# A change to a kernel

A Trainium2 kernel in raw Bass for eight cores. Each change is traced through the code before it is run; then its result is given, and at the end why.

## The reference

~~~python
import jax, jax.numpy as jnp
from jax import lax
import numpy as np
D_MODEL = 2048
BATCH = 4
SEQ = 2048
DEPTH = 1
CHUNK = 64
PLE_DIM = 256
EPS = 1e-6
MIX_A = D_MODEL // 2
CONV_GROUPS = 8
CONV_WIDTH = 3
MIX_B = D_MODEL // 2
GLA_HEADS = 4
GLA_DK_TOTAL = MIX_B // 2
GLA_DK = GLA_DK_TOTAL // GLA_HEADS
GLA_DV = MIX_B // GLA_HEADS
GLA_GATE_RANK = 16
GLA_TAU = 16.0
D_FF = ((8 * D_MODEL // 3 + 255) // 256) * 256
IN_SPLITS = (MIX_A, MIX_A, MIX_A,
             GLA_DK_TOTAL, GLA_DK_TOTAL, MIX_B, MIX_B, GLA_GATE_RANK,
             D_MODEL, D_MODEL)
IN_COLS = sum(IN_SPLITS)
kernel_name = "hybrid_shortconv_gla_gated_merge_block"
def rms_norm(x, gain):
    xf = x.astype(jnp.float32)
    y = xf * lax.rsqrt(jnp.mean(xf * xf, axis=-1, keepdims=True) + EPS)
    return (y * gain.astype(jnp.float32)).astype(x.dtype)
def short_conv_branch(u_x, u_b, u_c, conv_w, w_out):
    u = u_c * u_x
    y = lax.conv_general_dilated(
        u, conv_w[:, None, :].astype(u.dtype), window_strides=(1,),
        padding=[(CONV_WIDTH - 1, 0)],
        dimension_numbers=('NWC', 'WIO', 'NWC'),
        feature_group_count=MIX_A)
    return (u_b * y) @ w_out
def gla_branch(q, k, v, og, a_lr, w_alpha_up, b_alpha_up, head_gain, w_out):
    out_dtype = v.dtype
    bsz, seq = q.shape[0], q.shape[1]
    n = seq // CHUNK
    f32 = jnp.float32
    z = a_lr.astype(f32) @ w_alpha_up.astype(f32) + b_alpha_up.astype(f32)
    log_a = jax.nn.log_sigmoid(z) / GLA_TAU
    shp_k = (bsz, n, CHUNK, GLA_HEADS, GLA_DK)
    q = q.astype(f32).reshape(shp_k) * (GLA_DK ** -0.5)
    k = k.astype(f32).reshape(shp_k)
    v = v.astype(f32).reshape(bsz, n, CHUNK, GLA_HEADS, GLA_DV)
    b = jnp.cumsum(log_a.reshape(shp_k), axis=2)
    b_last = b[:, :, -1:]
    mid = b[:, :, CHUNK // 2:CHUNK // 2 + 1]
    a_fwd = jnp.einsum('bnthd,bnshd->bnhts', q * jnp.exp(b - mid), k * jnp.exp(mid - b))
    a_rev = jnp.einsum('bnthd,bnshd->bnhts', q * jnp.exp(mid - b), k * jnp.exp(b - mid))
    lower = jnp.tril(jnp.ones((CHUNK, CHUNK), dtype=bool))
    att = jnp.where(lower, a_fwd, a_rev)
    o_intra = jnp.einsum('bnhts,bnshv->bnthv', att, v)
    u_c = jnp.einsum('bnshd,bnshv->bnhdv', k * jnp.exp(b_last - b), v)
    decay = jnp.exp(b_last[:, :, 0])
    def step(state, inp):
        dec, upd = inp
        return dec[..., None] * state + upd, state
    s0 = jnp.zeros((bsz, GLA_HEADS, GLA_DK, GLA_DV), f32)
    _, s_in = lax.scan(step, s0, (jnp.moveaxis(decay, 1, 0), jnp.moveaxis(u_c, 1, 0)))
    s_in = jnp.moveaxis(s_in, 0, 1)
    o_inter = jnp.einsum('bnthd,bnhdv->bnthv', q * jnp.exp(b), s_in)
    o = (o_intra + o_inter).reshape(bsz, seq, GLA_HEADS, GLA_DV)
    o = o * lax.rsqrt(jnp.mean(o * o, axis=-1, keepdims=True) + EPS) * head_gain.astype(f32)
    o = o.reshape(bsz, seq, MIX_B) * jax.nn.silu(og.astype(f32))
    return o.astype(out_dtype) @ w_out
def setup_inputs(seed: int = 0) -> dict:
    key = jax.random.key(seed)
    ks = jax.random.split(key, 24)
    f32 = jnp.float32
    def nrm(k, shape, scale):
        return jax.random.normal(k, shape, f32) * scale
    def gain(k, dim):
        return 1.0 + 0.05 * jax.random.normal(k, (DEPTH, dim), f32)
    return {
        "x": nrm(ks[0], (BATCH, SEQ, D_MODEL), 1.0),
        "p": nrm(ks[1], (DEPTH, BATCH, SEQ, PLE_DIM), 1.0),
        "w_in": nrm(ks[2], (DEPTH, D_MODEL, IN_COLS), D_MODEL ** -0.5),
        "conv_w": nrm(ks[3], (DEPTH, CONV_WIDTH, MIX_A), CONV_WIDTH ** -0.5),
        "w_a_out": nrm(ks[4], (DEPTH, MIX_A, D_MODEL), MIX_A ** -0.5),
        "w_alpha_up": nrm(ks[5], (DEPTH, GLA_GATE_RANK, GLA_DK_TOTAL), GLA_GATE_RANK ** -0.5),
        "b_alpha_up": nrm(ks[6], (DEPTH, GLA_DK_TOTAL), 0.1),
        "gla_head_gain": gain(ks[7], GLA_DV),
        "w_b_out": nrm(ks[8], (DEPTH, MIX_B, D_MODEL), MIX_B ** -0.5),
        "w_mix_out": nrm(ks[9], (DEPTH, D_MODEL, D_MODEL), D_MODEL ** -0.5),
        "g_pre_mix": gain(ks[10], D_MODEL),
        "g_post_mix": gain(ks[11], D_MODEL),
        "g_pre_ffn": gain(ks[12], D_MODEL),
        "g_post_ffn": gain(ks[13], D_MODEL),
        "w_ff_gate": nrm(ks[14], (DEPTH, D_MODEL, D_FF), D_MODEL ** -0.5),
        "w_ff_up": nrm(ks[15], (DEPTH, D_MODEL, D_FF), D_MODEL ** -0.5),
        "w_ff_down": nrm(ks[16], (DEPTH, D_FF, D_MODEL), D_FF ** -0.5),
        "g_pre_ple": gain(ks[17], D_MODEL),
        "g_post_ple": gain(ks[18], D_MODEL),
        "w_ple_gate": nrm(ks[19], (DEPTH, D_MODEL, D_MODEL), D_MODEL ** -0.5),
        "w_ple_proj": nrm(ks[20], (DEPTH, PLE_DIM, D_MODEL), PLE_DIM ** -0.5),
    }
def reference(x, p, w_in, conv_w, w_a_out, w_alpha_up, b_alpha_up, gla_head_gain,
              w_b_out, w_mix_out, g_pre_mix, g_post_mix, g_pre_ffn, g_post_ffn,
              w_ff_gate, w_ff_up, w_ff_down, g_pre_ple, g_post_ple,
              w_ple_gate, w_ple_proj):
    split_idx = [int(c) for c in np.cumsum(IN_SPLITS)[:-1]]
    for i in range(DEPTH):
        h = rms_norm(x, g_pre_mix[i])
        proj = h @ w_in[i]
        (a_x, a_b, a_c, q, k, v, og, a_lr, gate_a, gate_b) = jnp.split(proj, split_idx, axis=-1)
        y_a = short_conv_branch(a_x, a_b, a_c, conv_w[i], w_a_out[i])
        y_b = gla_branch(q, k, v, og, a_lr, w_alpha_up[i], b_alpha_up[i],
                         gla_head_gain[i], w_b_out[i])
        mix = jax.nn.sigmoid(gate_a) * y_a + jax.nn.sigmoid(gate_b) * y_b
        x = x + rms_norm(mix @ w_mix_out[i], g_post_mix[i])
        h = rms_norm(x, g_pre_ffn[i])
        f = (jax.nn.silu(h @ w_ff_gate[i]) * (h @ w_ff_up[i])) @ w_ff_down[i]
        x = x + rms_norm(f, g_post_ffn[i])
        h = rms_norm(x, g_pre_ple[i])
        e = jax.nn.sigmoid(h @ w_ple_gate[i]) * (p[i] @ w_ple_proj[i])
        x = x + rms_norm(e, g_post_ple[i])
    return x
~~~

## The kernel

This version passes the check below. Parts that the changes do not touch are left out, as marked.

~~~python
import numpy as np
from contextlib import ExitStack
import ml_dtypes
import concourse.bass as bass
import concourse.mybir as mybir
from concourse.bass_utils import run_bass_kernel_spmd
F32 = mybir.dt.float32
BF16 = mybir.dt.bfloat16
AF = mybir.ActivationFunctionType
ALU = mybir.AluOpType
D = 2048
DFF = 5632
NTOK = 1024
# ... lines 14 to 17 left out
RING = 36864
# ... lines 19 to 24 left out
    def __init__(self, name, base=None):
        self.name = name
        self.w = {}
        self.r = {}
        self.base = dict(base) if base else {}
# ... lines 30 to 34 left out
class Eng:
    def __init__(self, name, sem):
        self.name = name
        self.sem = sem
        self.count = 0
        self.waited = {}
        self.prog = []
class Prog:
    def __init__(self, nc):
        self.nc = nc
        self.semcount = {}
        self.engs = {
            "pe": Eng("pe", "c_pe"),
            "act": Eng("act", "c_act"),
            "dve": Eng("dve", "c_dve"),
            "sp": Eng("sp", None),
            "pool": Eng("pool", None),
        }
        self.semnames = ["c_pe", "c_act", "c_dve"]
# ... lines 54 to 62 left out
    def _needs(self, E, reads, writes, partw):
# ... lines 64 to 74 left out
        for s, v in need.items():
            if E.name == "pe" and s == "c_pe":
                continue
            if E.waited.get(s, 0) < v:
                waits.append((s, v))
# ... lines 80 to 91 left out
    def emit(self, en, fn, reads=(), writes=(), partw=(), inc=True):
        E = self.engs[en]
        reads, writes, partw = self._flat(reads), self._flat(writes), self._flat(partw)
# ... lines 95 to 99 left out
        waits = self._needs(E, reads, writes, partw)
# ... lines 101 to 108 left out
        E.prog.append((waits, fn, incs))
        self._mark(ev, reads, writes, partw)
    def dma(self, en, sem, fn, reads=(), writes=(), partw=()):
        E = self.engs[en]
        if sem not in self.semcount:
            self.semcount[sem] = 0
            self.semnames.append(sem)
        reads, writes, partw = self._flat(reads), self._flat(writes), self._flat(partw)
        waits = self._needs(E, reads, writes, partw)
        self.semcount[sem] += 16
        ev = (sem, self.semcount[sem])
        E.prog.append((waits, fn, [(sem, 16)]))
        self._mark(ev, reads, writes, partw)
    def final_wait(self, en, sems):
        E = self.engs[en]
        waits = [(s, self.semcount[s]) for s in sems if self.semcount.get(s, 0) > 0]
        E.prog.append((waits, None, []))
    def replay(self):
        nc = self.nc
        with ExitStack() as st:
            H = {}
            for s in self.semnames:
                H[s] = st.enter_context(nc.semaphore(s))
# ... lines 132 to 147 left out
class Region:
    def __init__(self, lo, hi, ap, base):
        self.lo, self.hi, self.ap, self.base = lo, hi, ap, base
        self.bufs = []
    def buf(self, name):
        b = Buf(name, self.base)
        self.bufs.append(b)
        return b
class Mem:
    def __init__(self, nc, nbytes):
        self.t = nc.alloc_sbuf_tensor("arena", [128, nbytes // 4], F32)
        self.free = [(0, nbytes)]
        self.past = []
    def view(self, lo, nbytes, dt, pat=None, **kw):
        v = self.t[:, lo // 4:(lo + nbytes) // 4]
        if dt != F32:
            v = v.bitcast(dt)
        return v.rearrange(pat, **kw) if pat is not None else v
    def events(self, lo, hi):
        base = {}
        for a, b, bufs in self.past:
            if a < hi and lo < b:
                for x in bufs:
                    merge(base, x.all_events())
        return base
    def take(self, nbytes, dt=F32, pat=None, top=False, **kw):
        need = (nbytes + 63) // 64 * 64
        holes = sorted(self.free, reverse=top)
        for a, b in holes:
            if b - a >= need:
                lo = b - need if top else a
                self.free.remove((a, b))
                if lo > a:
                    self.free.append((a, lo))
                if lo + need < b:
# ... lines 183 to 188 stand in the diff
            self.free.append((r.lo, r.hi))
        merged = []
        for a, b in sorted(self.free):
            if merged and merged[-1][1] == a:
                merged[-1] = (merged[-1][0], b)
            else:
                merged.append((a, b))
        self.free = merged
def build_program():
    nc = bass.Bass("TRN2", target_bir_lowering=False)
    P = Prog(nc)
    def din(name, shape, dt=F32):
        return nc.dram_tensor(name, list(shape), dt, kind="ExternalInput").ap()
    x_d = din("x", [NTOK, D])
    xp_d = din("xp", [NTOK, D])
    p_d = din("p", [NTOK, 256])
# ... lines 205 to 211 left out
    w_mix = din("w_mix", [4, 128, 8192])
    w_ffu = din("w_ffu", [44, 128, 4096])
    w_fd = din("w_fd", [4, 128, 44 * 512])
    w_ple = din("w_ple", [4, 128, 9216])
    gcol_d = din("gcol", [128, 48])
    gpost_d = din("gpost", [3, D])
    convw_d = din("convw", [128, 24])
    waug_d = din("waug", [33, 512])
    hg_d = din("hg", [1, 256])
    ident_d = din("ident", [128, 128], BF16)
    mfr_d = din("mfr", [128, 256], BF16)
# ... lines 223 to 230 stand in the diff
        def __init__(self, which):
            self.which = which
            self.n = 0
        def next(self):
            i = self.which[self.n % len(self.which)]
            self.n += 1
            return banks[i], bankbufs[i]
    every = Banks(list(range(8)))
    dense = Banks([0, 1, 2, 3])
    little = Banks([4, 5, 6, 7])
# ... lines 241 to 252 stand in the diff
    hstat = const(8 * 4 * 4, F32, "p (a b) -> p a b", a=8)
    nbt = const(64, F32)
# ... lines 255 to 261 stand in the diff
    hstb = [Buf(f"hst{i}") for i in range(8)]
    nbb = [Buf(f"nb{h}") for h in range(4)]
    uhb = Buf("uh")
    hThb = Buf("hTh")
    ring = {"at": 0, "n": 0, "live": []}
    wsems = [Buf(f"wsem{j}") for j in range(6)]
    def wload(src):
        n = src.shape[-1]
        nbytes = (n * 2 + 63) // 64 * 64
        if ring["at"] + nbytes > RING:
            ring["at"] = 0
        lo, hi = ring["at"], ring["at"] + nbytes
# ... lines 274 to 281 left out
        buf = Buf("w", base)
        ring["live"] = kept + [(lo, hi, buf)]
        flat = M.view(ring_lo + lo, n * 2, BF16)
        j = ring["n"] % len(wsems)
        ring["n"] += 1
        P.dma("pool", f"w{j}", lambda e: e.dma_start(out=flat, in_=src, max_dma_last_dim=8192), writes=[buf, wsems[j]])
        return flat, buf
    def wfixed(region, name, src):
        b = region.buf(name)
        P.dma("pool", f"wf_{name}", lambda e: e.dma_start(out=region.ap, in_=src, max_dma_last_dim=8192), writes=[b])
        return b
    def k3(flat, k):
        return flat.rearrange("p (k c) -> p k c", k=k)
    def act(out, in_, func, reads, writes=(), partw=(), **kw):
        P.emit("act", lambda e: e.activation(out=out, in_=in_, func=func, **kw), reads=reads, writes=writes, partw=partw)
    def tt(out, in0, in1, op, reads, writes=(), partw=()):
        P.emit("dve", lambda e: e.tensor_tensor(out=out, in0=in0, in1=in1, op=op), reads=reads, writes=writes, partw=partw)
    def stt(out, in0, scalar, in1, op0, op1, reads, writes=(), partw=()):
        P.emit("dve", lambda e: e.scalar_tensor_tensor(out=out, in0=in0, scalar=scalar, in1=in1, op0=op0, op1=op1), reads=reads, writes=writes, partw=partw)
    def mm(out_ap, bb, pairs, reads, first=True, start=True, stop=True):
        n = len(pairs)
        for j, (l, r) in enumerate(pairs):
            P.emit("pe", lambda e, l=l, r=r, j=j: e.matmul(out_ap, lhsT=l, rhs=r, start=(start and j == 0), stop=(stop and j == n - 1)),
                   reads=reads if j == 0 else (), writes=[bb] if (j == 0 and first) else (),
                   partw=[bb] if (j == 0 and not first) else (), inc=(j == n - 1))
    def transposes(bk, bb, ins, reads):
        ptv = bk[:, :].bitcast(BF16)
        n = len(ins)
        for j, a in enumerate(ins):
            P.emit("pe", lambda e, j=j, a=a: e.transpose(out=ptv[:, j * 128:(j + 1) * 128], in_=a, identity=ident),
                   reads=list(reads) + [cb] if j == 0 else (), writes=[bb] if j == 0 else (), inc=(j == n - 1))
        return ptv
    def rstd_ops(st, sb, n):
        act(st[:, 1:2], st[:, 0:1], AF.Ln, [sb], [sb], scale=1.0 / n, bias=EPS)
        act(st[:, 2:3], st[:, 1:2], AF.Exp, [sb], [sb], scale=-0.5)
    for dst, src in [(ident, ident_d), (gcol, gcol_d.rearrange("p (a b) -> p a b", a=3)),
                     (mfr, mfr_d.rearrange("p (a b) -> p a b", a=2)),
                     (convw, convw_d.rearrange("p (a b) -> p a b", a=8)),
                     (waug[0:33, :], waug_d), (cmask, cm_d)]:
# ... lines 321 to 324 left out
    class Stage:
        def __init__(self, name, n, nbytes, dt):
            self.regs = [M.take(nbytes, dt) for _ in range(n)]
            self.bufs = [r.buf(f"{name}{j}") for j, r in enumerate(self.regs)]
            self.name = name
            self.n = 0
        def next(self):
            j = self.n % len(self.regs)
            self.n += 1
            return j, self.regs[j].ap, self.bufs[j]
        def drop(self):
            M.drop(*self.regs)
    def load_tile(stage, src, row, reads=()):
        j, ap, b = stage.next()
        P.dma("sp", f"ld_{stage.name}{j}", lambda e: e.dma_start(out=ap, in_=src[row:row + 128, :]), reads=reads, writes=[b])
        return ap, b
    def norm_stat(i, x, xbuf, xn, xnb):
        act(xn, x, AF.Square, [xbuf], [xnb, stb[i]], accum_out=stats[:, i, 0:1])
        rstd_ops(stats[:, i, :], stb[i], D)
    def norm_xn(i, x, xbuf, xn, xnb):
        P.emit("dve", lambda e: e.tensor_scalar(out=xn, in0=x, scalar1=stats[:, i, 2:3], scalar2=None, op0=ALU.mult),
               reads=[xbuf, stb[i]], writes=[xnb])
    def norm_tp(pool, xn, xnb):
        out = []
        for half in range(2):
            bk, bb = pool.next()
            ptv = transposes(bk, bb, [xn[:, (half * 8 + j) * 128:(half * 8 + j + 1) * 128] for j in range(8)], [xnb])
            out.append((ptv, bb, half))
        return out
    def norm_ev(tps, gi, hT, hTb):
# ... lines 355 to 366 stand in the diff
    augb = [aug_r.buf("aug0"), aug_r.buf("aug1")]
    kdp_r = M.take(8192, BF16, "p (i c) -> p i c", i=8)
    kdp = kdp_r.ap
    kdpb = [kdp_r.buf(f"kdp{i}") for i in range(8)]
    aug = aug_r.ap
    order = [4, 5, 6, 7, 0, 1, 2, 3]
    xin = {}
    def p_load(i):
        xin[i] = load_tile(xst, xp_d, i * 128)
# ... lines 376 to 405 left out
        bk, bb = dense.next()
# ... lines 407 to 409 left out
        bk, bb = pool.next()
        mm(bk[:, :], bb, [(waug[0:33, h * 128:(h + 1) * 128], aug[0:33, half * 512:(half + 1) * 512])], [augb[half], cb])
        act(sp, bk[:, :], AF.Exp, [bb], [spb], scale=-1.0)
        act(sp, sp, AF.Ln, [spb], [spb], bias=1.0)
# ... lines 414 to 420 left out
    def prefix_half(half, n0, between):
# ... lines 422 to 433 left out
        def flip(h):
            bk, bb = little.next()
            kdT = kdT_r[h % 2].ap
            ptv = transposes(bk, bb, [kdT[:, i * 128:(i + 1) * 128] for i in range(4)], [kdTb[h % 2]])
            act(kdp[:, half * 4:half * 4 + 4, h * 128:(h + 1) * 128], ptv[:, 0:512].rearrange("p (i t) -> p i t", i=4), AF.Copy,
                [bb], partw=kdpb[half * 4:half * 4 + 4])
# ... lines 440 to 466 left out
    def o_load(i):
        own[i] = [load_tile(xst, x_d, i * 128)]
    def o_prep(i):
        _, xn, xnb = xn_own.next()
        own[i] += [(xn, xnb)]
        norm_stat(i, *own[i][0], xn, xnb)
        norm_xn(i, *own[i][0], xn, xnb)
    for i in range(3):
# ... lines 475 to 481 stand in the diff
    GT = GT_r.ap
    GTb = GT_r.buf("GT")
    o_prep(0)
    for c in range(16):
        bk, bb = dense.next()
        mm(bk[:, :], bb, [(xnp[i].ap[:, c * 128:(c + 1) * 128], kdp[:, i, :]) for i in order],
           [[xnpb[i] for i in order], [kdpb[i] for i in order]])
        act(GT[:, c, :], bk[:, :], AF.Copy, [bb], partw=[GTb], scale=gcol[:, 0, c:c + 1])
        if c % 2 == 1:
# ... lines 491 to 493 left out
            norm_ev(norm_tp(little, *own[i][1]), 0, hT[:, :, i * 128:(i + 1) * 128], hTb[i])
            if i + 3 < 8:
                o_load(i + 3)
    M.drop(*xnp, kdp_r, *ep_r, *kdT_r)
    xn_own.drop()
    xst.drop()
    wq_r = M.take(16384, BF16)
    wqb = wfixed(wq_r, "wq", w_q)
    wq = k3(wq_r.ap, 16)
# ... lines 503 to 509 stand in the diff
    kdb = [[r.buf(f"kd{j}{h}") for h in range(2)] for j, r in enumerate(kd_r)]
    v_r = [M.take(4096, BF16, "p (i c) -> p i c", i=4) for _ in range(2)]
    vb = [[r.buf(f"v{j}{i}") for i in range(4)] for j, r in enumerate(v_r)]
    SO_r = [M.take(2048, F32) for _ in range(4)]
    SOb = [r.buf(f"so{j}") for j, r in enumerate(SO_r)]
    QK_r = [[M.take(1024, BF16) for _ in range(6)] for _ in range(3)]
    QKb = [[r.buf(f"qk{j}{n}") for n, r in enumerate(rs)] for j, rs in enumerate(QK_r)]
    E_r = [M.take(2048, F32) for _ in range(4)]
    Eb_ = [r.buf(f"E{j}") for j, r in enumerate(E_r)]
    kT_r = [M.take(1024, BF16) for _ in range(2)]
    kTb = [r.buf(f"kT{j}") for j, r in enumerate(kT_r)]
    sbf_r = [M.take(512, BF16) for _ in range(6)]
    sbfb = [r.buf(f"sbf{j}") for j, r in enumerate(sbf_r)]
    ubt_r = [M.take(1024, BF16) for _ in range(4)]
    ubtb = [r.buf(f"ubt{j}") for j, r in enumerate(ubt_r)]
    atm_r = [M.take(512, BF16, "p (a b) -> p a b", a=2) for _ in range(2)]
    atmb = [r.buf(f"atm{j}") for j, r in enumerate(atm_r)]
    atT_r = [M.take(256, BF16) for _ in range(2)]
    atTb = [r.buf(f"atT{j}") for j, r in enumerate(atT_r)]
    on_r = M.take(1024, F32)
    onb = on_r.buf("on")
    jk_r = M.take(512, BF16)
    jkb = jk_r.buf("jk")
# ... lines 533 to 546 left out
        act(F_, R_, AF.Exp, [Rb], [Fb], scale=-TAU)
        act(R_, R_, AF.Exp, [Rb], [Rb], scale=TAU)
        act(K_, K_, AF.Exp, [Kb], [Kb], scale=TAU)
        act(C, C, AF.Exp, [Cb], [Cb], scale=-TAU)
# ... lines 551 to 553 left out
        def __init__(self, n):
            self.pair, self.half = n // 2, n % 2
            self.j = n % 2
            self.sets = {}
            self.sb = {}
            self.ts = slice(self.half * 512, (self.half + 1) * 512)
            self.hb = hTb[self.half * 4:self.half * 4 + 4]
# ... lines 561 to 671 left out
    dec_r = [M.take(64, F32) for _ in range(4)]
# ... lines 673 to 675 left out
        pair, half = n // 2, n % 2
# ... lines 677 to 689 left out
    for n, stp in enumerate(steps):
        if stp.half == 0:
            flat, wb = wload(w_v[stp.pair])
            wvs[stp.pair] = [(k3(flat, 16), wb)]
            wv, wvb = wvs[stp.pair][0]
            flat, wb = wload(w_og[stp.pair])
# ... lines 696 to 704 left out
        if stp.half == 0:
            for h in (stp.pair * 2, stp.pair * 2 + 1):
                bk, bb = dense.next()
                c0 = (h % 2) * 256
                mm(bk[:, 0:256], bb, [(GT[:, c, h * 128:(h + 1) * 128], wv[:, c, c0:c0 + 256]) for c in range(16)], [GTb, wvb])
                act(S[:, h, :], bk[:, 0:256], AF.Copy, [bb], [Sb[h]])
        while pending:
# ... lines 712 to 718 stand in the diff
    uxb = [r.buf(f"ux{j}") for j, r in enumerate(ux_r)]
    u_r = [M.take(514 * 4, F32) for _ in range(2)]
    ub_ = [r.buf(f"u{j}") for j, r in enumerate(u_r)]
    y_r = [M.take(2048, F32) for _ in range(2)]
    yb = [r.buf(f"y{j}") for j, r in enumerate(y_r)]
    hal_r = M.take(64, F32)
    halb = hal_r.buf("hal")
    for cc in range(8):
        flat, wb = wload(w_conv[cc])
        wx, wbb, wc = [k3(flat[:, j * 2048:(j + 1) * 2048], 16) for j in range(3)]
        for half in range(2):
# ... lines 730 to 747 left out
            tt(u[:, 2:514], bkc[:, :], ux, ALU.mult, [bbc, uxb[q]], partw=[ub_[q]])
            run_small()
            bkb, bbb = dense.next()
            mm(bkb[:, :], bbb, [(wbb[:, k, :], hT[:, k, ts]) for k in range(16)], [wb, hb])
            P.emit("dve", lambda e, u=u, y=y, cc=cc: e.tensor_scalar(out=y, in0=u[:, 0:512], scalar1=convw[:, cc, 0:1], scalar2=None, op0=ALU.mult),
                   reads=[ub_[q], cb], writes=[yb[q]])
            for j in (1, 2):
                stt(y, u[:, j:j + 512], convw[:, cc, j:j + 1], y, ALU.mult, ALU.add, [ub_[q], cb, yb[q]], [yb[q]])
            tt(ua[:, cc, ts], bkb[:, :], y, ALU.mult, [bbb, yb[q]], partw=[uab])
# ... lines 757 to 765 stand in the diff
    sgab = [r.buf(f"sga{j}") for j, r in enumerate(sga_r)]
    sgc_r = [M.take(2048, F32) for _ in range(2)]
    sgcb = [r.buf(f"sgc{j}") for j, r in enumerate(sgc_r)]
    for dc in range(16):
        flat, wb = wload(w_gate[dc])
        wa = k3(flat[:, 0:1024], 8)
        wga = k3(flat[:, 1024:3072], 16)
        wbo = k3(flat[:, 3072:4096], 8)
        wgb = k3(flat[:, 4096:6144], 16)
        for half in range(2):
# ... lines 776 to 781 left out
            bgb, bbgb = every.next()
            mm(bgb[:, :], bbgb, [(wgb[:, k, :], hT[:, k, ts]) for k in range(16)], [wb, hb])
            act(sgc, bgb[:, :], AF.Sigmoid, [bbgb], [sgcb[half]])
            bya, bbya = every.next()
            mm(bya[:, :], bbya, [(wa[:, k, :], ua[:, k, ts]) for k in range(8)], [wb, uab])
            tt(sga, bya[:, :], sga, ALU.mult, [bbya, sgab[half]], [sgab[half]])
            byb, bbyb = every.next()
            mm(byb[:, :], bbyb, [(wbo[:, k, :], ubT[:, k, ts]) for k in range(8)], [wb, ubTb])
# ... lines 790 to 879 stand in the diff
        q = sg_n["n"] % 2
        sg_n["n"] += 1
# ... lines 882 to 915 stand in the diff
        mm(bk[:, :], bb, [(hid[part * 11 + k][:, i * 128:(i + 1) * 128], wv_[:, k, :]) for k in range(11)],
           [wb, hidb[part * 11][i // 4], hidb[part * 11 + 10][i // 4]], first=(part == 0), start=(part == 0), stop=(part == 3))
    def fd_load(cbk, part):
# ... lines 919 to 929 stand in the diff
            fd_load(cbk, part)
            for i in range(8):
# ... lines 932 to 988 stand in the diff
        bufs.append(wb)
    ple_part(0, 0, 10)
# ... lines 991 to 1056 stand in the diff
def make_consts():
    s = np.arange(128)[:, None]
    t = np.arange(128)[None, :]
    same = (s // 64) == (t // 64)
    mf = (same & (s <= t)).astype(np.float32)
    mr = (same & (s > t)).astype(np.float32)
    mfr = np.concatenate([mf, mr], axis=1).astype(ml_dtypes.bfloat16)
# ... lines 1064 to 1066 left out
def make_in_maps(inputs):
# ... lines 1068 to 1075 left out
    waug = np.zeros((33, 512), np.float32)
    waug[0:16] = f(inputs["w_alpha_up"])[0]
    waug[32] = f(inputs["b_alpha_up"])[0]
    hg = f(inputs["gla_head_gain"])[0].reshape(1, 256)
    ident, mfr, cm = make_consts()
# ... lines 1081 to 1085 left out
    one = lambda a: np.ascontiguousarray(a)
# ... lines 1087 to 1103 left out
        b, half = c // 2, c % 2
# ... lines 1105 to 1116 left out
        b, half = c // 2, c % 2
        out[b, half * NTOK:(half + 1) * NTOK] = np.asarray(res.results[c]["out"], dtype=np.float32)
    return out
~~~

## The check

Each version is built for the chip and then run in the instruction-level simulator with its race detector on. The run must end, and the outputs must be finite and agree with the reference within bounds. A version can fail by a data race, a semaphore race, a deadlock, NaN or inf, wrong values, a read of memory that it has not written, or a refusal by the build. The simulator fills memory that was never written with NaN and refuses most reads of bytes that still belong to an earlier tile. The race detector takes semaphore waits and drains, with what follows from them, as order. Queue order serves between TensorE's matmuls and transposes, except in the row-tile case below; on another engine it does not order a compute instruction's write after an earlier compute instruction's read, whatever the distance. It also counts as data races, when nothing orders them, two engines on one PSUM bank and 32-partition quadrant, reads included; two matmuls from different row tiles of one tiling mode into one bank and quadrant; and two Pool instructions in which different Q7 cores both read or both write the same 16 partitions, the cores being counted from each operand's start partition. A wait on an engine's compute instruction covers its earlier compute instructions. Most reads of SBUF or PSUM bytes last written under another tensor's name are refused, padding included.

## Change 1, to the kernel above

~~~diff
--- before.py
+++ after.py
@@ -183,6 +183,14 @@
                     self.free.append((lo + need, b))
                 return Region(lo, lo + need, self.view(lo, nbytes, dt, pat, **kw), self.events(lo, lo + need))
         raise AssertionError(f"no room for {nbytes}: {sorted(self.free)}")
+    def take_at(self, lo, nbytes, dt=F32, pat=None, **kw):
+        hi = lo + nbytes
+        for a, b in self.free:
+            if a <= lo and hi <= b:
+                self.free.remove((a, b))
+                self.free += [x for x in ((a, lo), (hi, b)) if x[0] < x[1]]
+                return Region(lo, hi, self.view(lo, nbytes, dt, pat, **kw), self.events(lo, hi))
+        raise AssertionError(f"{lo}:{hi} is not free: {sorted(self.free)}")
     def drop(self, *regions):
         for r in regions:
             self.past.append((r.lo, r.hi, r.bufs))
@@ -223,8 +231,7 @@
     cm_d = din("cm", [128, 512])
     out_d = nc.dram_tensor("out", [NTOK, D], F32, kind="ExternalOutput").ap()
     x1_d = nc.dram_tensor("x1s", [NTOK, D], F32, kind="Internal").ap()
-    x2_d = nc.dram_tensor("x2s", [NTOK, D], F32, kind="Internal").ap()
-    M = Mem(nc, 206 * 1024)
+    M = Mem(nc, 212800)
     banks = [nc.alloc_psum_tensor(f"bank{i}", [128, 512], F32) for i in range(8)]
     bankbufs = [Buf(f"bank{i}") for i in range(8)]
     class Banks:
@@ -241,12 +248,8 @@
     def const(nbytes, dt=F32, pat=None, **kw):
         return M.take(nbytes, dt, pat, **kw).ap
     ident = const(256, BF16)
-    mfr = const(512, BF16, "p (a b) -> p a b", a=2)
     gcol = const(192, F32, "p (a b) -> p a b", a=3)
     convw = const(96, F32, "p (a b) -> p a b", a=8)
-    hgb = const(1024, F32)
-    waug = const(2048, F32)
-    cmask = const(2048, F32)
     ones = const(64, F32)
     stats = const(8 * 4 * 4, F32, "p (a b) -> p a b", a=8)
     ssqp = const(8 * 4 * 4, F32, "p (a b) -> p a b", a=8)
@@ -255,7 +258,11 @@
     uh = const(64, F32)
     hTh = const(16 * 2 * 2, BF16, "p (k t) -> p k t", k=16)
     ring_lo = M.take(RING).lo
-    cb = Buf("consts")
+    B0 = ring_lo + RING
+    gla_r = M.take(1024 + 2048 + 2048 + 512)
+    hgb, waug, cmask = [M.view(gla_r.lo + a, b, F32) for a, b in ((0, 1024), (1024, 2048), (3072, 2048))]
+    mfr = M.view(gla_r.lo + 5120, 512, BF16, "p (a b) -> p a b", a=2)
+    cb = gla_r.buf("consts")
     onesb = Buf("ones")
     stb = [Buf(f"st{i}") for i in range(8)]
     ssqpb = [Buf(f"ssqp{i}") for i in range(8)]
@@ -355,12 +362,12 @@
         for ptv, bb, half in tps:
             tt(hT[:, half * 8:(half + 1) * 8, :], ptv.rearrange("p (k t) -> p k t", k=8),
                gcol[:, gi, half * 8:(half + 1) * 8].unsqueeze(2).to_broadcast([128, 8, 128]), ALU.mult, [bb, cb], partw=[hTb])
+    hTp_r = M.take_at(B0 + 49152, 32768, BF16, "p (k t) -> p k t", k=16)
     xst = Stage("xst", 3, 8192, F32)
     wk_r = M.take(16384, BF16)
     wal_r = M.take(512, BF16)
     xnp = [M.take(4096, BF16) for _ in range(8)]
     xnpb = [r.buf(f"xnp{i}") for i, r in enumerate(xnp)]
-    hTp_r = M.take(32768, BF16, "p (k t) -> p k t", k=16)
     hTp = hTp_r.ap
     hTpb = [hTp_r.buf(f"hTp{i}") for i in range(8)]
     aug_r = M.take(4096, F32)
@@ -475,7 +482,7 @@
         o_load(i)
     prefix_half(0, 0, lambda h: None)
     M.drop(hTp_r)
-    hT_r = M.take(32768, BF16, "p (k t) -> p k t", k=16, top=True)
+    hT_r = M.take_at(hTp_r.lo, 32768, BF16, "p (k t) -> p k t", k=16)
     hT = hT_r.ap
     hTb = [hT_r.buf(f"hT{i}") for i in range(8)]
     GT_r = M.take(16384, BF16, "p (c d) -> p c d", c=16)
@@ -503,7 +510,7 @@
     S_r = M.take(4096, F32, "p (h v) -> p h v", h=4)
     S = S_r.ap
     Sb = [S_r.buf(f"S{h}") for h in range(4)]
-    ubT_r = M.take(16384, BF16, "p (k t) -> p k t", k=8)
+    ubT_r = M.take_at(B0 + 122880, 16384, BF16, "p (k t) -> p k t", k=8)
     ubT = ubT_r.ap
     ubTb = ubT_r.buf("ubT")
     kd_r = [M.take(2048, BF16, "p (i c) -> p i c", i=4) for _ in range(2)]
@@ -712,7 +719,7 @@
             run_small()
         pending = stp.small()
     M.drop(wk_r, wal_r, wq_r, GT_r, aug_r)
-    ua_r = M.take(16384, BF16, "p (k t) -> p k t", k=8)
+    ua_r = M.take_at(B0 + 5632, 16384, BF16, "p (k t) -> p k t", k=8)
     ua = ua_r.ap
     uab = ua_r.buf("ua")
     ux_r = [M.take(2048, F32) for _ in range(2)]
@@ -757,9 +764,9 @@
             run_small()
     while pending:
         run_small()
-    M.drop(S_r, *kd_r, *v_r, *SO_r, *[r for rs in QK_r for r in rs], *E_r, *kT_r, *sbf_r, *ubt_r, *atm_r, *atT_r, on_r, jk_r, *dec_r)
+    M.drop(gla_r, S_r, *kd_r, *v_r, *SO_r, *[r for rs in QK_r for r in rs], *E_r, *kT_r, *sbf_r, *ubt_r, *atm_r, *atT_r, on_r, jk_r, *dec_r)
     M.drop(*ux_r, *u_r, *y_r, hal_r)
-    mix_r = M.take(32768, BF16, "p (k t) -> p k t", k=16)
+    mix_r = M.take_at(B0 + 90112, 32768, BF16, "p (k t) -> p k t", k=16)
     mixT = mix_r.ap
     mixb = [mix_r.buf("mix0"), mix_r.buf("mix1")]
     sga_r = [M.take(2048, F32) for _ in range(2)]
@@ -790,90 +797,112 @@
             tt(sgc, byb[:, :], sgc, ALU.mult, [bbyb, sgcb[half]], [sgcb[half]])
             tt(mixT[:, dc, ts], sga, sgc, ALU.add, [sgab[half], sgcb[half]], partw=[mixb[half]])
     M.drop(hT_r, ua_r, ubT_r, *sga_r, *sgc_r)
-    def load_gb(j):
-        r = M.take(8192, F32)
-        b = r.buf("gb")
-        P.dma("sp", "ldg", lambda e: e.dma_start(out=r.ap, in_=gpost_d[j].partition_broadcast(128)), writes=[b])
-        return r, b
+    def at(lo, nbytes, dt=F32, pat=None, **kw):
+        return M.take_at(B0 + lo, nbytes, dt, pat, **kw)
+    def tile_at(lo, name):
+        r = at(lo, 4096, BF16, "p (k t) -> p k t", k=16)
+        return r, r.buf(name)
+    pT_r = at(147456, 4096, BF16, "p (k t) -> p k t", k=2)
+    pT = pT_r.ap
+    pTb = pT_r.buf("pT")
+    jk_r = at(159744, 1024, BF16)
+    jkb = jk_r.buf("jk")
+    jk = jk_r.ap
+    gbs_r = [at(139264 + 2048 * j, 2048) for j in range(4)]
+    gbs_b = [r.buf(f"gbs{j}") for j, r in enumerate(gbs_r)]
+    def gain(j, cbk):
+        ap, b = gbs_r[cbk].ap, gbs_b[cbk]
+        P.dma("sp", f"ldg{cbk}", lambda e: e.dma_start(out=ap, in_=gpost_d[j, cbk * 512:(cbk + 1) * 512].partition_broadcast(128)), writes=[b])
     x1b = [Buf(f"x1d{i}") for i in range(8)]
-    x2b = [Buf(f"x2d{i}") for i in range(8)]
     class Post:
-        def __init__(self, m, mb, xtile, spill, spillb, gi, hTn, hTnb, xn_stage, gb, gbb, jk, jkb_, pool=every):
-            self.pool = pool
-            self.m, self.mb, self.xtile, self.spill, self.spillb = m, mb, xtile, spill, spillb
-            self.gi, self.hTn, self.hTnb, self.xn_stage = gi, hTn, hTnb, xn_stage
-            self.gb, self.gbb, self.jk, self.jkb = gb, gbb, jk, jkb_
-            self.xn = {}
-        def evict(self, bk, bb, i, cbk):
-            cs = slice(cbk * 512, (cbk + 1) * 512)
-            act(self.jk, bk[:, :], AF.Square, [bb], [self.jkb], [ssqpb[i]], accum_out=ssqp[:, i, cbk:cbk + 1])
-            tt(self.m[i][:, cs], bk[:, :], self.gb[:, cs], ALU.mult, [bb, self.gbb], partw=[self.mb[i]])
-        def rstd(self, i):
-            st = stats[:, i, :]
-            P.emit("dve", lambda e: e.reduce_sum(out=st[:, 0:1], in_=ssqp[:, i, :], axis=mybir.AxisListType.X), reads=[ssqpb[i]], writes=[stb[i]])
-            rstd_ops(st, stb[i], D)
-        def add(self, i):
-            x, xb_ = self.xtile(i)
-            m = self.m[i]
-            stt(m, m, stats[:, i, 2:3], x, ALU.mult, ALU.add, [xb_, stb[i]], [self.mb[i]])
-            P.dma("sp", f"spill{i}", lambda e: e.dma_start(out=self.spill[i * 128:(i + 1) * 128, :], in_=m), reads=[self.mb[i]], writes=[self.spillb[i]])
-            _, xn, xnb = self.xn_stage.next()
-            self.xn[i] = (xn, xnb)
-            norm_stat(i, m, self.mb[i], xn, xnb)
-        def scale(self, i):
-            norm_xn(i, self.m[i], self.mb[i], *self.xn[i])
-        def flip(self, i):
-            norm_ev(norm_tp(self.pool, *self.xn[i]), self.gi, self.hTn[i], self.hTnb[i])
-    def last_step(post, j):
-        if j < 8:
-            post.rstd(j)
-        if 1 <= j <= 8:
-            post.scale(j - 1)
-        if j < 8:
-            post.add(j)
-        if 2 <= j <= 9:
-            post.flip(j - 2)
-    m_r = [M.take(8192, F32) for _ in range(8)]
+        def __init__(self, parts, whole, spill, gi, hTn, hTnb, xn, xnb, pool, after_add):
+            self.parts, self.whole, self.spill = parts, whole, spill
+            self.gi, self.hTn, self.hTnb, self.xn, self.xnb = gi, hTn, hTnb, xn, xnb
+            self.pool, self.after_add = pool, after_add
+        def one(self, j):
+            st = stats[:, j, :] if j < 8 else None
+            if j < 8:
+                P.emit("dve", lambda e: e.reduce_sum(out=st[:, 0:1], in_=ssqp[:, j, :], axis=mybir.AxisListType.X), reads=[ssqpb[j]], writes=[stb[j]])
+                rstd_ops(st, stb[j], D)
+                r2 = st[:, 2:3]
+                for out, m, x, rds, wr in self.parts(j):
+                    stt(out, m, r2, x, ALU.mult, ALU.add, [stb[j]] + rds, wr)
+                if self.spill is not None:
+                    done, doneb = self.whole(j)
+                    P.dma("sp", f"spill{j}", lambda e: e.dma_start(out=self.spill[j * 128:(j + 1) * 128, :], in_=done), reads=[doneb], writes=[x1b[j]])
+                self.after_add(j)
+            if 1 <= j <= 8:
+                i = j - 1
+                t, tb = self.whole(i)
+                xn, xnb = self.xn[i % 2], self.xnb[i % 2]
+                norm_stat(i, t, tb, xn, xnb)
+                act(xn, t, AF.Copy, [tb, stb[i]], [xnb], scale=stats[:, i, 2:3])
+        def two(self, j):
+            if 2 <= j <= 9:
+                i = j - 2
+                norm_ev(norm_tp(self.pool, self.xn[i % 2], self.xnb[i % 2]), self.gi, self.hTn[i], self.hTnb[i])
+    def paced(post, at1, at2):
+        todo = {}
+        for j in range(10):
+            if j in at1:
+                todo.setdefault(at1[j], []).append(lambda j=j: post.one(j))
+            if j in at2:
+                todo.setdefault(at2[j], []).append(lambda j=j: post.two(j))
+        return todo
+    m_r = [at(8192 + 8192 * i, 8192) for i in range(8)]
     mb = [r.buf(f"m{i}") for i, r in enumerate(m_r)]
-    xst = Stage("xs1", 3, 8192, F32)
-    xn_s = Stage("xn1", 3, 4096, BF16)
-    gb_r, gbb = load_gb(0)
-    jk_r = M.take(1024, BF16)
-    jkb = jk_r.buf("jk1")
+    xs_r = [at(lo, 8192) for lo in (73728, 81920, 122880)]
+    xs_b = [r.buf(f"xs{j}") for j, r in enumerate(xs_r)]
+    xn_r = [at(131072 + 4096 * j, 4096, BF16) for j in range(2)]
+    xn_b = [r.buf(f"xnm{j}") for j, r in enumerate(xn_r)]
     mt_rd = [Buf(f"mixrd{i}") for i in range(8)]
     hT2 = mixT
     hT2b = [Buf(f"hT2{i}") for i in range(8)]
-    xres = {}
+    def load_res(i):
+        if i < 8:
+            P.dma("sp", f"ld_xs{i % 3}", lambda e: e.dma_start(out=xs_r[i % 3].ap, in_=x_d[i * 128:(i + 1) * 128, :]), writes=[xs_b[i % 3]])
     for i in range(3):
-        xres[i] = load_tile(xst, x_d, i * 128)
-    def x_of(i):
-        return xres[i]
-    post = Post([r.ap for r in m_r], mb, x_of, x1_d, x1b, 1, [hT2[:, :, i * 128:(i + 1) * 128] for i in range(8)], hT2b, xn_s, gb_r.ap, gbb, jk_r.ap, jkb)
+        load_res(i)
     for cbk in range(4):
-        flat, wb = wload(w_mix[cbk])
-        wv_ = k3(flat, 16)
-        for i in range(8):
+        gain(0, cbk)
+    post = Post(lambda j: [(m_r[j].ap, m_r[j].ap, xs_r[j % 3].ap, [xs_b[j % 3]], [mb[j]])], lambda j: (m_r[j].ap, mb[j]), x1_d,
+                1, [hT2[:, :, i * 128:(i + 1) * 128] for i in range(8)], hT2b, [r.ap for r in xn_r], xn_b, every, lambda j: load_res(j + 3))
+    todo = paced(post, {j: 2 * j for j in range(9)}, {j: 2 * j + 1 for j in range(2, 10)})
+    n_blk = {"n": 0}
+    def step():
+        for f in todo.pop(n_blk["n"], ()):
+            f()
+        n_blk["n"] += 1
+    ring["at"] = 16384
+    mixw = {}
+    for cbk, tiles in ((0, range(8)), (1, range(8)), (2, range(4)), (3, range(4)), (2, range(4, 8)), (3, range(4, 8))):
+        if cbk not in mixw:
+            flat, wb = wload(w_mix[cbk])
+            mixw[cbk] = (k3(flat, 16), wb)
+        wv_, wb = mixw[cbk]
+        cs = slice(cbk * 512, (cbk + 1) * 512)
+        for i in tiles:
             bk, bb = every.next()
             mm(bk[:, :], bb, [(mixT[:, k, i * 128:(i + 1) * 128], wv_[:, k, :]) for k in range(16)], [wb, mixb[i // 4], mt_rd[i]])
-            post.evict(bk, bb, i, cbk)
+            act(jk, bk[:, :], AF.Square, [bb], [jkb], [ssqpb[i]], accum_out=ssqp[:, i, cbk:cbk + 1])
+            tt(m_r[i].ap[:, cs], bk[:, :], gbs_r[cbk].ap, ALU.mult, [bb, gbs_b[cbk]], partw=[mb[i]])
             if cbk == 3:
                 hT2b[i].base = mt_rd[i].all_events()
-                last_step(post, i)
-                if i + 3 < 8:
-                    xres[i + 3] = load_tile(xst, x_d, (i + 3) * 128)
+            if cbk == 3 or (cbk == 2 and i >= 4):
+                step()
     hid_r, hid, hidb = [], [], []
-    def take_hid(n):
-        r = M.take(n * 2048, BF16, "p (k t) -> p k t", k=n)
+    def take_hid(lo, n):
+        r = at(lo, n * 2048, BF16, "p (k t) -> p k t", k=n)
         bs = [r.buf(f"hid{len(hid_r)}{s}") for s in range(2)]
         hid_r.append(r)
         for k in range(n):
             hid.append(r.ap[:, k, :])
             hidb.append(bs)
-    take_hid(4)
-    sg_r = [M.take(2048, F32) for _ in range(2)]
+    take_hid(0, 4)
+    sg_r = [at(151552 + 2048 * j, 2048) for j in range(2)]
     sgb2 = [r.buf(f"sgf{j}") for j, r in enumerate(sg_r)]
     sg_n = {"n": 0}
-    def ff_up(w, wb, fc, half):
+    def ff_up(w, wb, fc, half, between=None):
         wg, wu = k3(w[:, 0:2048], 16), k3(w[:, 2048:4096], 16)
         ts = slice(half * 512, (half + 1) * 512)
         hb = hT2b[half * 4:half * 4 + 4]
@@ -882,34 +911,55 @@
         bg, bbg = every.next()
         mm(bg[:, :], bbg, [(wg[:, k, :], hT2[:, k, ts]) for k in range(16)], [wb, hb])
         act(sg_r[q].ap, bg[:, :], AF.Silu, [bbg], [sgb2[q]])
+        if between is not None:
+            between()
         bu, bbu = every.next()
         mm(bu[:, :], bbu, [(wu[:, k, :], hT2[:, k, ts]) for k in range(16)], [wb, hb])
         tt(hid[fc][:, ts], bu[:, :], sg_r[q].ap, ALU.mult, [bbu, sgb2[q]], partw=[hidb[fc][half]])
+        if between is not None:
+            between()
     first = []
-    last_step(post, 8)
     for fc in range(4):
         first.append(wload(w_ffu[fc]))
-        ff_up(*first[fc], fc, 0)
-        if fc == 0:
-            last_step(post, 9)
+        ff_up(*first[fc], fc, 0, step)
+    for n in sorted(todo):
+        for f in todo[n]:
+            f()
     for fc in range(4):
         ff_up(*first[fc], fc, 1)
-    M.drop(*m_r, gb_r, jk_r)
-    xst.drop()
-    xn_s.drop()
-    for n in (7, 11, 11, 11):
-        take_hid(n)
+    M.drop(*m_r, *xs_r, *xn_r)
+    for lo, n in ((8192, 7), (22528, 11), (45056, 11), (67584, 11)):
+        take_hid(lo, n)
+    pst = [at(131072 + 1024 * j, 1024) for j in range(2)]
+    pstb = [r.buf(f"pst{j}") for j, r in enumerate(pst)]
+    pbf = [at(133120 + 512 * j, 512, BF16) for j in range(2)]
+    pbfb = [r.buf(f"pbf{j}") for j, r in enumerate(pbf)]
+    def embed(i):
+        j = i % 2
+        P.dma("sp", f"ldp{j}", lambda e: e.dma_start(out=pst[j].ap, in_=p_d[i * 128:(i + 1) * 128, :]), writes=[pstb[j]])
+        P.emit("dve", lambda e: e.tensor_copy(out=pbf[j].ap, in_=pst[j].ap), reads=[pstb[j]], writes=[pbfb[j]])
+    def embed_flip(i):
+        j = i % 2
+        bk, bb = every.next()
+        ptv = transposes(bk, bb, [pbf[j].ap[:, 0:128], pbf[j].ap[:, 128:256]], [pbfb[j]])
+        act(pT[:, :, i * 128:(i + 1) * 128], ptv[:, 0:256].rearrange("p (k t) -> p k t", k=2), AF.Copy, [bb], partw=[pTb])
     for fc in range(4, 44):
         w, wb = wload(w_ffu[fc])
         for half in range(2):
             ff_up(w, wb, fc, half)
+        if 8 <= fc < 16:
+            embed(fc - 8)
+        if 9 <= fc < 17:
+            embed_flip(fc - 9)
     mix_r.bufs += hT2b + mt_rd
-    M.drop(mix_r, *sg_r)
-    m_r = [M.take(8192, F32) for _ in range(8)]
+    M.drop(mix_r, *sg_r, *pst, *pbf)
+    m_r = [at(90112 + 6144 * i, 6144) for i in range(8)]
     mb = [r.buf(f"mf{i}") for i, r in enumerate(m_r)]
-    gb_r, gbb = load_gb(1)
-    jk_r = M.take(1024, BF16)
-    jkb = jk_r.buf("jk2")
+    tl_r = [at(151552 + 2048 * j, 2048) for j in range(4)]
+    tl = [r.ap for r in tl_r] + [m_r[j].ap[:, 1024:1536] for j in range(4)]
+    tlb = [r.buf(f"tl{j}") for j, r in enumerate(tl_r)] + [mb[j] for j in range(4)]
+    for cbk in range(4):
+        gain(1, cbk)
     fdw = {}
     def down(cbk, part, i, bk, bb):
         wv_, wb = fdw[(cbk, part)]
@@ -919,11 +969,14 @@
         flat, wb = wload(w_fd[cbk][:, part * 5632:(part + 1) * 5632])
         fdw[(cbk, part)] = (k3(flat, 11), wb)
     def evict(i, cbk, bk, bb):
-        cs = slice(cbk * 512, (cbk + 1) * 512)
-        act(jk_r.ap, bk[:, :], AF.Square, [bb], [jkb], [ssqpb[i]], accum_out=ssqp[:, i, cbk:cbk + 1])
-        tt(m_r[i].ap[:, cs], bk[:, :], gb_r.ap[:, cs], ALU.mult, [bb, gbb], partw=[mb[i]])
+        act(jk, bk[:, :], AF.Square, [bb], [jkb], [ssqpb[i]], accum_out=ssqp[:, i, cbk:cbk + 1])
+        if cbk < 3:
+            tt(m_r[i].ap[:, cbk * 512:(cbk + 1) * 512], bk[:, :], gbs_r[cbk].ap, ALU.mult, [bb, gbs_b[cbk]], partw=[mb[i]])
+        else:
+            tt(tl[i], bk[:, :], gbs_r[cbk].ap, ALU.mult, [bb, gbs_b[cbk]], [tlb[i]])
     while every.n % 8:
         every.next()
+    ring["at"] = 0
     for cbk in range(3):
         bks = [every.next() for _ in range(8)]
         for part in range(4):
@@ -932,57 +985,64 @@
                 down(cbk, part, i, *bks[i])
                 if part == 3:
                     evict(i, cbk, *bks[i])
+        gain(2, cbk)
     bks = [every.next() for _ in range(8)]
     first4, last4 = range(4), range(4, 8)
-    hT3, hT3b = {}, {}
-    def take_hT3(i):
-        r = M.take(4096, BF16, "p (k t) -> p k t", k=16)
-        hT3[i], hT3b[i] = r.ap, r.buf(f"hT3{i}")
+    hT3, hT3b, hT3r = {}, {}, {}
+    X_r, X, Xb = {}, {}, {}
+    def take_X(i, lo):
+        X_r[i] = at(lo, 8192)
+        X[i], Xb[i] = X_r[i].ap, X_r[i].buf(f"X{i}")
+        P.dma("sp", f"ldX{i}", lambda e: e.dma_start(out=X[i], in_=x1_d[i * 128:(i + 1) * 128, :]), reads=[x1b[i]], writes=[Xb[i]])
+    def take_hT3(i, lo):
+        hT3r[i], hT3b[i] = tile_at(lo, f"hT3{i}")
+        hT3[i] = hT3r[i].ap
+    take_X(0, 160768)
+    take_hT3(4, 168960)
+    post = None
+    def after_add(j):
+        if j == 3:
+            M.drop(tl_r[2], tl_r[3])
+            take_hT3(5, 155648)
     for part, tiles in ((0, first4), (0, last4), (1, first4), (2, first4), (1, last4), (3, first4), (2, last4), (3, last4)):
         if tiles is first4:
             fd_load(3, part)
-        if (part, tiles) == (3, first4):
-            M.drop(hid_r[2])
-            for i in first4:
-                take_hT3(i)
-            xst = Stage("xs2", 2, 8192, F32)
-            xn_s = Stage("xn2", 3, 4096, BF16)
-            for i in range(2):
-                xres[i] = load_tile(xst, x1_d, i * 128, reads=[x1b[i]])
-            post = Post([r.ap for r in m_r], mb, x_of, x2_d, x2b, 2, hT3, hT3b, xn_s, gb_r.ap, gbb, jk_r.ap, jkb, pool=Banks([0, 1, 2, 3]))
-        if (part, tiles) == (3, last4):
-            M.drop(hid_r[3])
-            for i in last4:
-                take_hT3(i)
         for i in tiles:
             down(3, part, i, *bks[i])
             if part == 3:
                 evict(i, 3, *bks[i])
-                last_step(post, i)
-                if i + 2 < 8:
-                    xres[i + 2] = load_tile(xst, x1_d, (i + 2) * 128, reads=[x1b[i + 2]])
+            if post is not None:
+                step()
         if (part, tiles) == (0, last4):
             M.drop(*hid_r[0:2])
+            take_X(1, 0)
+            take_X(2, 8192)
+            take_hT3(0, 16384)
+        if (part, tiles) == (1, last4):
+            M.drop(hid_r[2])
+            take_X(3, 20480)
+            xn_r = [at(28672 + 4096 * j, 4096, BF16) for j in range(2)]
+            xn_b = [r.buf(f"xnf{j}") for j, r in enumerate(xn_r)]
+            take_hT3(1, 36864)
+            take_hT3(6, 40960)
+            post = Post(lambda j: [(X[j][:, 0:1536], m_r[j].ap, X[j][:, 0:1536], [mb[j]], [Xb[j]]),
+                                   (X[j][:, 1536:2048], tl[j], X[j][:, 1536:2048], [tlb[j]], [Xb[j]])],
+                        lambda j: (X[j], Xb[j]), None, 2, hT3, hT3b, [r.ap for r in xn_r], xn_b, Banks([0, 1, 2, 3]), after_add)
+            todo = paced(post, {0: 0, 1: 3, 2: 6, 3: 9, 4: 11, 5: 13, 6: 15, 7: 17, 8: 19}, {2: 7, 3: 10, 4: 12, 5: 13, 6: 15, 7: 17, 8: 19, 9: 20})
+            n_blk["n"] = 0
+        if (part, tiles) == (2, last4):
+            M.drop(hid_r[3])
+            take_X(4, 45056)
+            take_X(5, 53248)
+            take_hT3(2, 61440)
     M.drop(hid_r[4])
-    pT_r = M.take(4096, BF16, "p (k t) -> p k t", k=2)
-    pT = pT_r.ap
-    pTb = pT_r.buf("pT")
-    pst = Stage("pst", 2, 1024, F32)
-    pbf = Stage("pbf", 2, 512, BF16)
-    for i in range(8):
-        pf, pfb = load_tile(pst, p_d, i * 128)
-        _, pb, pbb = pbf.next()
-        P.emit("dve", lambda e, o=pb, a=pf: e.tensor_copy(out=o, in_=a), reads=[pfb], writes=[pbb])
-        bk, bb = every.next()
-        ptv = transposes(bk, bb, [pb[:, 0:128], pb[:, 128:256]], [pbb])
-        act(pT[:, :, i * 128:(i + 1) * 128], ptv[:, 0:256].rearrange("p (k t) -> p k t", k=2), AF.Copy, [bb], partw=[pTb])
+    take_X(6, 65536)
+    take_X(7, 73728)
+    take_hT3(3, 81920)
+    take_hT3(7, 86016)
     ple = {}
-    def ple_part(s, c0, c1, region=None):
-        src = w_ple[s][:, c0 * 512:c1 * 512]
-        if region is None:
-            flat, wb = wload(src)
-        else:
-            flat, wb = region.ap, wfixed(region, f"ple{s}", src)
+    def ple_part(s, c0, c1):
+        flat, wb = wload(w_ple[s][:, c0 * 512:c1 * 512])
         w = k3(flat, c1 - c0)
         cols, bufs = ple.setdefault(s, ([], []))
         cols += [w[:, k, :] for k in range(c1 - c0)]
@@ -991,66 +1051,69 @@
     ple_part(0, 10, 18)
     ple_part(1, 0, 7)
     ple_part(1, 7, 18)
-    sgd_r = [M.take(2048, F32, top=True) for _ in range(2)]
-    sgdb = [r.buf(f"sgd{j}") for j, r in enumerate(sgd_r)]
-    gb3_r, gb3b = load_gb(2)
-    jk3_r = M.take(1024, BF16, top=True)
-    jk3b = jk3_r.buf("jk3")
-    e_r, eb = {}, {}
+    gain(2, 3)
     n_e = {"n": 0}
-    def ple_block(i, s):
+    late = {}
+    def ple_mm(i, s):
         cols, wb = ple[s]
         wg, wp = cols[:16], cols[16:]
         ts = slice(i * 128, (i + 1) * 128)
-        cs = slice(s * 512, (s + 1) * 512)
-        q = n_e["n"] % 2
-        n_e["n"] += 1
-        sg, sb_ = sgd_r[q].ap, sgdb[q]
         bp, bbp = every.next()
         mm(bp[:, :], bbp, [(pT[:, k, ts], wp[k]) for k in range(2)], [wb, pTb])
         bg, bbg = every.next()
         mm(bg[:, :], bbg, [(hT3[i][:, k, :], wg[k]) for k in range(16)], [wb, hT3b[i]])
-        act(sg, bg[:, :], AF.Sigmoid, [bbg], [sb_])
+        return bp, bbp, bg, bbg
+    def gate(sg, sb_, bg, bbg, table):
+        if table:
+            act(sg, bg[:, :], AF.Sigmoid, [bbg], [sb_])
+        else:
+            act(sg, bg[:, :], AF.Exp, [bbg], [sb_], scale=-1.0)
+            act(sg, sg, AF.Ln, [sb_], [sb_], bias=1.0)
+            act(sg, sg, AF.Exp, [sb_], [sb_], scale=-1.0)
+    def ple_block(i, s, table):
+        bp, bbp, bg, bbg = ple_mm(i, s)
+        q = n_e["n"] % 2
+        n_e["n"] += 1
+        sg, sb_ = tl[q], tlb[q]
+        gate(sg, sb_, bg, bbg, table)
         tt(sg, bp[:, :], sg, ALU.mult, [bbp, sb_], [sb_])
-        act(jk3_r.ap, sg, AF.Square, [sb_], [jk3b], [ssqpb[i]], accum_out=ssqp[:, i, s:s + 1])
-        tt(e_r[i].ap[:, cs], sg, gb3_r.ap[:, cs], ALU.mult, [sb_, gb3b], partw=[eb[i]])
-    def finish(i):
+        act(jk, sg, AF.Square, [sb_], [jkb], [ssqpb[i]], accum_out=ssqp[:, i, s:s + 1])
+        tt(m_r[i].ap[:, s * 512:(s + 1) * 512], sg, gbs_r[s].ap, ALU.mult, [sb_, gbs_b[s]], partw=[mb[i]])
+    def rstd_of(i):
         st = stats[:, i, :]
         P.emit("dve", lambda e: e.reduce_sum(out=st[:, 0:1], in_=ssqp[:, i, :], axis=mybir.AxisListType.X), reads=[ssqpb[i]], writes=[stb[i]])
         rstd_ops(st, stb[i], D)
-        x, xb_ = xres[i]
-        e_ = e_r[i].ap
-        stt(e_, e_, st[:, 2:3], x, ALU.mult, ALU.add, [xb_, stb[i]], [eb[i]])
-        P.dma("sp", f"stx{i}", lambda e: e.dma_start(out=out_d[i * 128:(i + 1) * 128, :], in_=e_), reads=[eb[i]])
+    def finish(i):
+        r = stats[:, i, 2:3]
+        sg, sb_ = late[i]
+        stt(X[i][:, 0:1536], m_r[i].ap, r, X[i][:, 0:1536], ALU.mult, ALU.add, [mb[i], stb[i]], [Xb[i]])
+        stt(X[i][:, 1536:2048], sg, r, X[i][:, 1536:2048], ALU.mult, ALU.add, [sb_, stb[i]], [Xb[i]])
+        P.dma("sp", f"stx{i}", lambda e: e.dma_start(out=out_d[i * 128:(i + 1) * 128, :], in_=X[i]), reads=[Xb[i]])
+    for s, tiles in ((0, first4), (1, first4), (0, last4), (1, last4)):
+        for i in tiles:
+            ple_block(i, s, False)
+            step()
+    assert not todo, todo
+    ple_part(2, 0, 18)
     for i in range(8):
-        last_step(post, 8 + i)
-        if i == 1:
-            M.drop(gb_r, jk_r)
-        e_r[i] = M.take(8192, F32)
-        eb[i] = e_r[i].buf(f"e{i}")
-        ple_block(i, 0)
-        if i >= 1:
-            M.drop(m_r[i - 1])
-    M.drop(m_r[7])
-    xst.drop()
-    xn_s.drop()
-    pst.drop()
-    pbf.drop()
-    r2 = M.take(18432, BF16)
-    xst = Stage("xs3", 3, 8192, F32)
-    ple_part(2, 0, 18, r2)
+        ple_block(i, 2, True)
+    ple_part(3, 0, 18)
     for i in range(8):
-        ple_block(i, 1)
-    ple_part(3, 0, 18)
-    for i in range(3):
-        xres[i] = load_tile(xst, x2_d, i * 128, reads=[x2b[i]])
-    for i in range(8):
-        ple_block(i, 2)
-    for i in range(8):
-        ple_block(i, 3)
-        finish(i)
-        if i + 3 < 8:
-            xres[i + 3] = load_tile(xst, x2_d, (i + 3) * 128, reads=[x2b[i + 3]])
+        bp, bbp, bg, bbg = ple_mm(i, 3)
+        q = n_e["n"] % 2
+        n_e["n"] += 1
+        sg, sb_ = tl[q], tlb[q]
+        late[i] = (sg, sb_)
+        gate(sg, sb_, bg, bbg, False)
+        if i > 0:
+            rstd_of(i - 1)
+        tt(sg, bp[:, :], sg, ALU.mult, [bbp, sb_], [sb_])
+        act(jk, sg, AF.Square, [sb_], [jkb], [ssqpb[i]], accum_out=ssqp[:, i, 3:4])
+        tt(sg, sg, gbs_r[3].ap, ALU.mult, [sb_, gbs_b[3]], [sb_])
+        if i > 0:
+            finish(i - 1)
+    rstd_of(7)
+    finish(7)
     P.final_wait("sp", [f"stx{i}" for i in range(8)])
     P.replay()
     return nc
~~~

### Trace

1. Hunks in order.
 - `take_at` takes fixed bytes out of one free hole. The arena goes from 210944 to 212800 bytes, and `x2_d` is removed.
 - `hgb`, `waug`, `cmask`, `mfr` move into `gla_r`, 5632 bytes after the ring. `cb` becomes a buf of that region.
 - `hTp`, `hT`, `ubT`, `ua` and `mix` get fixed offsets from `B0`.
 - The gains become four 2048-byte buffers with sems `ldg0..3`. `Post` becomes `one`/`two`, paced by `step`.
 - The w_mix order changes and `ring["at"]` is set to 16384, later to 0.
 - p tiles are embedded during the FFN. FFN output is 6144 bytes per tile plus tails `tl`.
 - x2 stays in SBUF as `X`. PLE gates mostly become Exp/Ln/Exp, and the finish is interleaved.

2. Does the arena hold the layout? Constants total 256+192+128+64+128+128+128+64+64+64 = 1216 bytes, so B0 = 1216+36864 = 38080. The highest use is `take_hT3(4, 168960)`, which ends at B0+173056 = 211136, below 212800. The arena is below 208 KiB = 212992, which the Trainium skill's SBUF page gives as about what is usable on trn2. 192 bytes remain for the builder's small constants; any use of them by the builder is not printed.

3. Early placement, relative to B0. `gla_r` is 0..5632 and hTp is 49152..81920. The xst stage is 5632..30208, wk ends at 46592, wal at 47104. The eight xnp are 81920..114688, aug ends at 118784 and kdp at 126976. hT retakes hTp's bytes right after `M.drop(hTp_r)`, and `self.events(lo, hi)` carries the old readers. After `xst.drop()`, wq takes 5632..22016, so ua at 5632 is free once wq is dropped. ubT wants 122880..139264. kdp is gone by then, but where GT lies depends on the sizes of `ep_r`, `kdT_r` and `xn_own`, which are left out. If GT starts below 139264 the build asserts; this cannot be settled from the print.

4. Is `gla_r` reused too soon? It is dropped after `while pending: run_small()`, and sga then lands at 0. Its events are those of `cb`. Printed uses such as the `waug` matmul list `cb`; the small-step readers of `hgb` and `cmask` are left out. `ident`, `gcol` and `convw` are outside the region, so later reads under `cb` touch live bytes.

5. Mix-stage bytes: hid0 0..8192; m 8192..73728; xs 73728, 81920 and 122880; mix 90112..122880; xn 131072..139264; gains to 147456; pT to 151552; sg to 155648; jk 159744..160768. All are disjoint. Then hid 8192→22528→45056→67584→90112 fills exactly. pst and pbf lie at 131072..134144, after xs and xn are dropped.

6. Ring under w_mix, 16384 bytes each: cbk0 at 16384, cbk1 wraps to 0, cbk2 at 16384, cbk3 at 0. cbk2 and cbk3, used alternately, do not overlap. The four w_ffu loads go to 16384, 24576, 0 and 8192 and stay live together. The overlap code is left out; the printed `ring["live"] = kept + [(lo, hi, buf)]` keeps address intervals, so a moved cursor is still compared by bytes.

7. Mix pacing. Steps 0..3 are cbk3 tiles 0..3, 4..7 are cbk2 tiles 4..7, 8..11 are cbk3 tiles 4..7, and 12..19 lie inside `ff_up(..., 0, step)`. `one(4)` runs at step 8, just after tile 4's last evict; `one(5)` at 10 follows the evict before step 9. Tile 3 is flipped by `two(5)` at 11, before half 0 is read; tile 7 by `two(9)` at 19, before half 1. Can a flip overwrite mixT while it is read? `hT2b[i].base = mt_rd[i].all_events()` is set at cbk==3, when all four column blocks of tile i have been issued. The first flip, tile 0, is at step 5. xs slot j%3 is reloaded in `after_add` through `writes=[xs_b[i % 3]]`, after the add.

8. Late binding: emitted lambdas run at replay, while `m_r`, `mb` and `xn_r` are rebound. In `gain`, `ap` is local. In `load_res`, `xs_r` is never rebound. `take_X` uses a dict with a parameter, and `one` uses locals `st` and `done`. The `parts` lambdas are called at emission, before the rebinding. No stale name is found.

9. FFN output. m is 90112..139264 and `tl_r` 151552..159744. `tl[4+j]` is `m_r[j]` columns 1024..1535, bytes that hold tile j's third block. Is it still needed? Steps 0..3 are (3,first4), 4..7 (2,last4), 8..11 (3,last4). `evict(4)` precedes step 8 and `one(0)` ran at 0. `evict(5)` precedes 9, with `one(1)` at 3. `evict(6)` precedes 10, with `one(2)` at 6. `evict(7)` precedes 11, with `one(3)` at 9. Since `tlb[4+j]` is `mb[j]`, the write waits for that read through the shared buf.

10. Region reuse by X. hid0/1 drop → X1 0, X2 8192, hT3[0] 16384. hid2 drop → X3 20480..28672 across the merged hole, xn to 36864, hT3[1] and hT3[6] to 45056. hid3 drop → X4, X5, hT3[2] to 65536. hid4 drop → X6 65536, X7 to 81920, hT3[3] and hT3[7] to 90112. Each drop follows the last `down` of its part. hT3[5] takes `tl_r[2:4]` after `one(2)` and `one(3)` read them; PLE uses only tl[0] and tl[1].

11. w_fd ring: 11264 bytes, three slots from 0. Twelve loads precede cbk3, so parts 0,1,2 take slots 0,1,2 and part 3 takes slot 0 after part 0's last use. PLE pieces go to 11264..21504, ..29696, ..36864 exactly (the test is `>`), then 0..11264. s=2 goes to 11264..29696 after s=0 ended. s=3 wraps to 0..18432 over s=1 and s=2, whose reads are already issued and waited for.

12. PSUM: flips use `Banks([0, 1, 2, 3])`. The first is `two(2)` at step 7, after banks 0..3 were evicted, while 4..7 still accumulate. No group's bits are cleared, since on the Trainium skill's PSUM page `first_mm` reaches only its own bank.

13. PLE order: `ple_block(2,0)` precedes step 14 and hT3[2] is flipped at 12. `ple_block(3,0)` precedes 15, with the flip at 13. Tile 7's flip at 20 precedes its block before step 23. Tiles 4..7 overwrite `m_r` from the block before step 20, and `one(7)` read it at 17. xn alternates safely: `one(4)` at 11 rewrites xn[1] after `two(3)` at 10. The last key is 20, so `assert not todo` holds.

14. Finish: X holds x2 and both stt list `[Xb[i]]`. `late[i]` in tl[i%2] is read by `finish(i)` before tile i+2 writes it. exp(-ln(1+exp(-g))) is sigmoid, finite for these gates. `ssqp` columns are rewritten only after the matching `reduce_sum`.

15. Weighing: no fault is found in the printed lines. The riskiest new access is the tail write into `m_r[0..3]`, closed by `tlb = ... + [mb[j] for j in range(4)]` together with the step numbers. What remains is a fixed offset meeting an unseen region, above all ubT against GT, or a constant read without `cb`. The forecast is a pass.

Verdict before the run: it passes the check (chance of passing: 85 in 100).

### Result

The version passed the check. It also gave the right result on a Trainium2 chip.

## Why change 1 passed

A near version gave wrong values:

~~~text
output 0 (4, 2048, 2048): relative error 9.572e-01 (under 2e-2 is asked for); farthest at (3, 1202, 258): 4.777390956878662 for -7.929801940917969
~~~

From that version to this one:

~~~diff
--- before.py
+++ after.py
@@ -829,6 +829,6 @@
                     stt(out, m, r2, x, ALU.mult, ALU.add, [stb[j]] + rds, wr)
                 if self.spill is not None:
-                    t, tb = self.whole(j)
-                    P.dma("sp", f"spill{j}", lambda e: e.dma_start(out=self.spill[j * 128:(j + 1) * 128, :], in_=t), reads=[tb], writes=[x1b[j]])
+                    done, doneb = self.whole(j)
+                    P.dma("sp", f"spill{j}", lambda e: e.dma_start(out=self.spill[j * 128:(j + 1) * 128, :], in_=done), reads=[doneb], writes=[x1b[j]])
                 self.after_add(j)
             if 1 <= j <= 8:
~~~

The rule comes from the code. `emit` and `dma` only store `fn`, and the chip calls are made at `P.replay()`, so a Python lambda reads its local's last value.

Inside `Post.one(j)` the spill is stored first. Then, for `1 <= j <= 8`, the same call runs `t, tb = self.whole(i)` with `i = j - 1`. In the near version the spill lambda read `in_=t`, so for j = 1..7 it sent tile j−1 into tile j's rows of `x1_d`; only tile 0 was right. `reads=[tb]` was evaluated at the call, so its wait named tile j and stayed well formed. Tile j−1 had been finished in an earlier call, so no error was raised and the values were finite but wrong. `take_X` loads those rows as the residual for the FFN and everything after it.

The message fits: the farthest row, 1202, is local row 178 of the second half, which is in tile 1. Relative error 9.572e-01 is the size expected when most residual rows come from other tokens.

This version names the pair `done, doneb`, which nothing in `one` rebinds. The later `t` is handed to `norm_stat` and `act` as arguments and so is bound at the call.

The trace in hindsight. The forecast was right. Step 8 decided it: it tested late binding and recorded that "`one` uses locals `st` and `done`". It did not say that `t` is rebound in the same call, which is the reason `done` is needed, and step 15 named the tail write in `m_r[0..3]` as the riskiest access instead. Steps 3 and 4 left doubts on unprinted lines: where GT lies against ubT, and whether the small-step readers of `hgb` and `cmask` list `cb`. The pass settles the first, and shows that no such reader fails the check. The right result on the chip also answers step 2's doubt over the 192 bytes.

To carry over. When operations are stored as lambdas and replayed later, check for each name a lambda captures whether the same function call assigns it again further down, especially where one call handles tile j and then tile j−1. The declared reads are bound earlier and will not reveal the mismatch.
